# A change to a kernel

A Trainium2 kernel in Tile. Each change is traced through the code before it is run; then its result is given, and at the end why.

## The inputs

From the reference program:

~~~python
D_MODEL = 1024
BATCH = 1
SEQ = 1024
DEPTH = 1
DEC_BATCH = 1
DEC_SEQ = 256
PAST_LEN = 128
D_CONV = D_MODEL
CONV_WIDTH = 3
D_MLSTM = D_MODEL
N_MLSTM_HEADS = 4
HEAD_DIM = D_MLSTM // N_MLSTM_HEADS
CHUNK = 128
N_GATE_SLOTS = 4
D_IN = 4 * D_CONV + 5 * D_MLSTM + N_GATE_SLOTS * N_MLSTM_HEADS + 2 * D_MODEL
EPS = 1e-6
NEG_BIG = -1e30
kernel_name = "hybrid_conv_mlstm_bidir_encoder"
_drawn_inputs = setup_inputs
def setup_inputs(seed: int = 0) -> dict:
    key = jax.random.key(seed)
    ks = jax.random.split(key, 20)
    f32 = jnp.float32
    D = D_MODEL
    nrm = lambda k, shape, s: jax.random.normal(k, shape, f32) * s
    forget_base = 3.0 + jnp.linspace(0.0, 3.0, N_MLSTM_HEADS, dtype=f32)
    b_gates = jnp.stack([
        nrm(ks[0], (DEPTH, N_MLSTM_HEADS), 0.1),
        forget_base + nrm(ks[1], (DEPTH, N_MLSTM_HEADS), 0.1),
        nrm(ks[2], (DEPTH, N_MLSTM_HEADS), 0.1),
        forget_base + nrm(ks[3], (DEPTH, N_MLSTM_HEADS), 0.1),
    ], axis=1)
    return {
        "x_prompt": nrm(ks[4], (BATCH, SEQ, D), 1.0),
        "x_sample": nrm(ks[5], (DEC_BATCH, DEC_SEQ, D), 1.0),
        "c_prompt": nrm(ks[6], (BATCH, D), 1.0),
        "c_sample": nrm(ks[7], (DEC_BATCH, D), 1.0),
        "w_ada": nrm(ks[8], (DEPTH, D, 3 * D), 0.1 * D ** -0.5),
        "b_ada": nrm(ks[9], (DEPTH, 3 * D), 0.02),
        "norm_g": 1.0 + nrm(ks[10], (DEPTH, D), 0.02),
        "w_in": nrm(ks[11], (DEPTH, D, D_IN), D ** -0.5),
        "b_gates": b_gates,
        "conv_w": nrm(ks[12], (DEPTH, CONV_WIDTH, D_CONV), CONV_WIDTH ** -0.5),
        "conv_b": nrm(ks[13], (DEPTH, D_CONV), 0.02),
        "mh_norm_g": 1.0 + nrm(ks[14], (DEPTH, D_MLSTM), 0.02),
        "w_proj_conv": nrm(ks[15], (DEPTH, D_CONV, D), D_CONV ** -0.5),
        "w_proj_mlstm": nrm(ks[16], (DEPTH, D_MLSTM, D), D_MLSTM ** -0.5),
        "w_out": nrm(ks[17], (DEPTH, D, D), D ** -0.5),
        "final_norm_g": 1.0 + nrm(ks[18], (D,), 0.02),
    }
def setup_inputs(seed=0):
    import zlib
    import numpy as np
    out = dict(_drawn_inputs(seed))
    spreads = {}
    factors = {'b_ada': 6.929,
     'norm_g': 8.0,
     'b_gates': 4.101,
     'conv_b': 172.109,
     'mh_norm_g': 200.0,
     'w_proj_mlstm': 3.117,
     'final_norm_g': 22.149}
    for name, (base, spread) in spreads.items():
        noise = np.random.default_rng([zlib.crc32(name.encode()), seed]).standard_normal(out[name].shape)
        drawn = base * np.exp(spread * noise) if base else spread * noise
        out[name] = jnp.asarray(drawn.astype(out[name].dtype))
    for name, factor in factors.items():
        out[name] = (out[name] * factor).astype(out[name].dtype)
    return out
~~~

## The kernel

This version passes the check below. Parts that the changes do not touch are left out, as marked.

~~~python
from contextlib import ExitStack
from itertools import chain
import concourse.bass as bass
import concourse.tile as tile
from concourse import mybir
from concourse.masks import make_identity
from concourse._compat import with_exitstack
F32 = mybir.dt.float32
F32R = mybir.dt.float32r
AF = mybir.ActivationFunctionType
ALU = mybir.AluOpType
DRAM = bass.MemoryType.DRAM
PSUM = bass.MemoryType.PSUM
P = 128
D = 1024
KT = D // P
T0, T1 = 1024, 256
T = T0 + T1
NH = 4
HD = 256
NC = T // P
EPS = 1e-6
NEG = -1e30
QC_F32 = False
OBS = [(0, 384), (384, 256), (640, 384), (1024, 256)]
HBS = [(0, T // 2), (T // 2, T // 2)]
TH2 = T // 2
TQ = T // 4
SEQS = [(0, 8), (8, 2)]
CB, CC, CX, CZ, CQ, CK, CV, CO, CMZ, CGP, CGM = (
    0, 1024, 2048, 3072, 4096, 5120, 6144, 7168, 8192, 9216, 9232)
def fp(ap):
    return ap.bitcast(F32)
@with_exitstack
# ... lines 35 to 40 left out
):
    nc = tc.nc
    V, A, G, PE = nc.vector, nc.scalar, nc.gpsimd, nc.tensor
    dma = nc.sync.dma_start
    def x_rows(c):
        return x_prompt[0, c * P:(c + 1) * P, :] if c < 8 else x_sample[0, (c - 8) * P:(c - 7) * P, :]
    def y_rows(c):
        return y_prompt[0, c * P:(c + 1) * P, :] if c < 8 else y_sample[0, (c - 8) * P:(c - 7) * P, :]
# ... lines 49 to 53 left out
    const = ctx.enter_context(tc.tile_pool(name="const", bufs=1))
    dram = ctx.enter_context(tc.tile_pool(name="dram", bufs=1, space=DRAM))
    pstack = ctx.enter_context(ExitStack())
    misc = [pstack.enter_context(tc.tile_pool(name="psA", bufs=2, space=PSUM))]
    def misc_tile():
        return misc[0].tile([P, 512], F32, tag="misc", name="misc")
    a_dr = dram.tile([P, P], F32, name="a_dr")
    zc_dr = dram.tile([D, T], F32, name="zc_dr")
    gb_dr = dram.tile([2, D], F32, name="gb_dr")
    yc_dr = dram.tile([D, T], F32, name="yc_dr")
    ym_dr = dram.tile([D, T], F32, name="ym_dr")
    og_dr = dram.tile([D, T], F32, name="og_dr")
    th_dr = dram.tile([2 * D, T], F32, name="th_dr")
    h12_dr = dram.tile([D // 2, TH2], F32, name="h12_dr")
    ident = const.tile([P, P], F32, name="ident")
    make_identity(nc, ident[:])
    masks = const.tile([P, 2, P], F32, name="masks")
    G.memset(masks[:], 0.0)
    G.affine_select(out=masks[:, 0, :], in_=masks[:, 0, :], pattern=[[-1, P]], compare_op=ALU.is_ge,
                    fill=NEG, base=0, channel_multiplier=1)
    G.affine_select(out=masks[:, 1, :], in_=masks[:, 1, :], pattern=[[1, P]], compare_op=ALU.is_ge,
                    fill=NEG, base=0, channel_multiplier=-1)
    ones = const.tile([P, P], F32, name="ones")
    G.memset(ones[:], 1.0)
    zero = const.tile([P, 1], F32, name="zero")
    V.memset(zero[:], 0.0)
    RC, RNG, RMH, RCW, RCB, RSH, NR = 0, 16, 24, 32, 56, 64, 80
    r0stack = ctx.enter_context(ExitStack())
    rows = r0stack.enter_context(tc.tile_pool(name="rows", bufs=1, side="right")).tile([P, P], F32, name="rows")
# ... lines 83 to 89 left out
    cols = const.tile([P, P], F32, name="cols")
# ... lines 91 to 94 left out
    mhq = const.tile([P, KT], F32, name="mhq")
    V.tensor_scalar(out=mhq[:], in0=cols[:, RMH:RMH + 8], scalar1=0.25, scalar2=None, op0=ALU.mult)
    cwh = const.tile([P, 32], F32, name="cwh")
    V.tensor_scalar(out=cwh[:], in0=cols[:, RCW:RCW + 32], scalar1=0.5, scalar2=None, op0=ALU.mult)
    b16 = const.tile([16, 1], F32, name="b16")
    dma(b16[:], b_gates.rearrange("a s h -> (a s h)").rearrange("(x o) -> x o", o=1))
    def rsqrt_newton(pool, out, v, n):
        r = pool.tile([P, n], F32, tag="rs_r", name="rs_r")
        t = pool.tile([P, n], F32, tag="rs_t", name="rs_t")
        A.activation(r[:], v, AF.Sqrt, bias=zero[:, 0:1], scale=1.0)
        V.reciprocal(r[:], r[:])
        V.tensor_tensor(out=t[:], in0=r[:], in1=r[:], op=ALU.mult)
        V.tensor_tensor(out=t[:], in0=t[:], in1=v, op=ALU.mult)
        V.tensor_scalar(out=t[:], in0=t[:], scalar1=-0.5, scalar2=1.5, op0=ALU.mult, op1=ALU.add)
        V.tensor_tensor(out=out, in0=t[:], in1=r[:], op=ALU.mult)
    def load_pair(pool, src, ca, cb, bufs):
        raws = []
        for j in range(2):
            raw = pool.tile([P, 4, 2 * P], F32, tag="raw", bufs=bufs, name="raw")
            if cb == ca + P:
                dma(raw[:], src[:, 4 * j:4 * j + 4, ca:ca + 2 * P])
            else:
                dma(raw[:, :, 0:P], src[:, 4 * j:4 * j + 4, ca:ca + P])
                dma(raw[:, :, P:2 * P], src[:, 4 * j:4 * j + 4, cb:cb + P])
            raws.append(raw)
        return raws
    def split_w(pool, src, eng, shape=(P, 4, P)):
        wh = pool.tile(list(shape), F32R, tag="wh", name="wh")
        wl = pool.tile(list(shape), F32R, tag="wl", name="wl")
        A.copy(wh[:], src)
        eng.tensor_tensor(out=wl[:], in0=src, in1=fp(wh[:]), op=ALU.subtract)
        return wh, wl
    s1 = const.tile([P, KT, 2], F32, name="s1")
    shf = const.tile([P, KT, 2], F32, name="shf")
    def quarter(pool, nm):
        return tuple(pool.tile([P, 4, TH2], F32R, name=nm + part) for part in "HL")
    wstack = ctx.enter_context(ExitStack())
    wp = wstack.enter_context(tc.tile_pool(name="wp", bufs=4))
    xstack = ctx.enter_context(ExitStack())
    cp = xstack.enter_context(tc.tile_pool(name="cp", bufs=5))
    xp = xstack.enter_context(tc.tile_pool(name="xp", bufs=17))
    def half(dt=F32):
        return xp.tile([P, TH2], dt, tag="xt", name="half")
    b11, b22, b12, b21 = ([half() for _ in range(4)] for _ in range(4))
    sstack = ctx.enter_context(ExitStack())
    psX = sstack.enter_context(tc.tile_pool(name="psX", bufs=1, space=PSUM))
    def acc2():
        return psX.tile([P, 2, 512], F32, tag="acc", bufs=3, name="accx")
    lo_, hi_ = slice(0, TH2), slice(TH2, T)
    adstack = ctx.enter_context(ExitStack())
    ad = adstack.enter_context(tc.tile_pool(name="ad", bufs=2, side="right"))
    xsstack = ctx.enter_context(ExitStack())
    xs = xsstack.enter_context(tc.tile_pool(name="xs", bufs=2))
    hand = ctx.enter_context(ExitStack())
    hand.enter_context(tc.manual_schedule(engines={e.engine for e in (V, A, G, PE)}))
    was, xin = [], []
    def load_x(c):
        xin.append(xs.tile([P, D], F32, tag="xin", bufs=10, name="xin"))
        dma(xin[c][:], x_rows(c))
    def load_a(n):
        raw = wp.tile([P, KT, P], F32, tag="raw", bufs=3, name="raw")
        dma(raw[:], win[:, :, CGM + n * P:CGM + (n + 1) * P])
        return raw
    def load_ada(kt):
        wa = ad.tile([P, 2 * D], F32, tag="wa", bufs=8, name="wa")
        dma(wa[:], wada[:, kt, 0:2 * D])
        was.append(wa)
    rst = xs.tile([P, NC], F32, bufs=1, name="rst")
    ssq = xs.tile([P, NC], F32, bufs=1, name="ssq")
    junk = [None]
    def squares(cs):
        for c in cs:
            A.activation(junk[0][:], xin[c][:], AF.Square, bias=zero[:, 0:1], scale=1.0, accum_out=ssq[:, c:c + 1])
    def norm(cs, eng):
        n, s = len(cs), slice(cs[0], cs[-1] + 1)
        V.tensor_scalar(out=ssq[:, s], in0=ssq[:, s], scalar1=1.0 / D, scalar2=EPS, op0=ALU.mult, op1=ALU.add)
        rsqrt_newton(xs, rst[:, s], ssq[:, s], n)
        for c in cs:
            eng.tensor_scalar(out=xin[c][:], in0=xin[c][:], scalar1=rst[:, c:c + 1], scalar2=None, op0=ALU.mult)
    def place(cs, kt):
        t0, tn = cs[0] * P, len(cs) * P
        return ((b11, b21), (b12, b22))[t0 // TH2][kt // 4][kt % 4][:, t0 % TH2:t0 % TH2 + tn]
    def turn(cs, kt):
        px = misc_tile()
        for j, c in enumerate(cs):
            PE.transpose(px[:, j * P:(j + 1) * P], xin[c][:, kt * P:(kt + 1) * P], ident[:])
        return px[:, :len(cs) * P]
    def affine(out, in_, kt, smp, act):
        sc, sh = s1[:, kt, smp:smp + 1], shf[:, kt, smp:smp + 1]
        if act:
            A.activation(out, in_, AF.Identity, bias=sh, scale=sc)
        else:
            V.tensor_scalar(out=out, in0=in_, scalar1=sc, scalar2=sh, op0=ALU.mult, op1=ALU.add)
    G0, G1, G2, G3 = range(0, 3), range(3, 5), range(5, 8), range(8, 10)
    for c in range(5):
        load_x(c)
    for kt in range(KT):
        load_ada(kt)
    fills = [load_a(0)]
    for c in range(5, 9):
        load_x(c)
    fills.append(load_a(2))
    cst = ad.tile([P, KT, 4], F32R, bufs=1, name="cst")
    cv_ = cols[:, 0:16].rearrange("p (s k) -> p k s", s=2)
    V.tensor_copy(cst[:, :, 0:2], cv_)
    V.tensor_tensor(out=cst[:, :, 2:4], in0=cv_, in1=fp(cst[:, :, 0:2]), op=ALU.subtract)
    junk[0] = xs.tile([P, D], F32, tag="xin", bufs=10, name="junk")
    pada = [acc2(), acc2()]
    def ada(kt):
        wah = ad.tile([P, D], F32R, tag="wah", name="wah")
        wal = ad.tile([P, D], F32R, tag="wal", name="wal")
        A.copy(wah[:], was[kt][:, D:2 * D])
        V.tensor_tensor(out=wal[:], in0=was[kt][:, D:2 * D], in1=fp(wah[:]), op=ALU.subtract)
        for j in range(2):
            js = slice(j * 512, (j + 1) * 512)
            PE.matmul(pada[0][0:2, j, :], cols[:, kt:kt + 9:8], was[kt][:, js], start=kt == 0, stop=kt == KT - 1)
        for n, w in enumerate((wah, wal)):
            for j in range(2):
                js = slice(j * 512, (j + 1) * 512)
                PE.matmul(pada[1][0:4, j, :], cst[:, kt, :], w[:, js],
                          start=kt == 0 and n == 0, stop=kt == KT - 1 and n == 1)
    for cs in (G0, G1):
        squares(cs)
        norm(cs, V)
    for kt in range(KT):
        (A.copy, V.tensor_copy)[kt % 2](place(G0, kt), turn(G0, kt))
    for kt in range(KT):
        ada(kt)
    mod = ad.tile([4, 2 * D], F32, tag="wa", bufs=8, name="mod")
    pm = misc_tile()
    for h, m in enumerate((2, 4)):
        for j in range(2):
            c0 = h * D + j * 512
            (V.tensor_copy, A.copy)[j](mod[0:m, c0:c0 + 512], pada[h][0:m, j, :])
    for r in range(2 * KT):
        h, k = r // KT, r % KT
        m, o = ((2, 2 * k), (4, 16 + 4 * k))[h]
        PE.transpose(pm[:, o:o + m], mod[0:m, r * P:(r + 1) * P], ident[0:m, 0:m])
    pmc = pm[:, 16:48].rearrange("p (r l s) -> p r l s", l=2, s=2)
    modT = ad.tile([P, KT, 2], F32, bufs=1, name="modT")
    def over(r0):
        return cols[:, r0:r0 + 8].unsqueeze(2).to_broadcast([P, KT, 2])
    V.tensor_tensor(out=modT[:], in0=pmc[:, :, 0, :], in1=over(RSH + 8), op=ALU.add)
    V.tensor_tensor(out=modT[:], in0=pmc[:, :, 1, :], in1=modT[:], op=ALU.add)
    V.scalar_tensor_tensor(out=s1[:], in0=modT[:], scalar=1.0, in1=over(RNG), op0=ALU.add, op1=ALU.mult)
    V.tensor_tensor(out=shf[:], in0=pm[:, 0:16].rearrange("p (r s) -> p r s", s=2), in1=over(RSH), op=ALU.add)
    adstack.close()
    hstack = ctx.enter_context(ExitStack())
    hp = hstack.enter_context(tc.tile_pool(name="hp", bufs=1, side="right"))
    B = {(0, 0): quarter(hp, "b00"), (1, 0): quarter(hp, "b10"), (1, 1): quarter(hp, "b11")}
    def product(w, mv):
        acc = acc2()
        wh, wl = w
        for k in range(4):
            mh, ml = MOV[mv, 0](k), MOV[mv, 1](k)
            for n, (st_, m_) in enumerate(((wh, mh), (wh, ml), (wl, mh))):
                for q in range(2):
                    PE.matmul(acc[:, q, 0:TQ], st_[:, k, :], m_[:, q * TQ:(q + 1) * TQ],
                              start=k == 0 and n == 0, stop=k == 3 and n == 2)
        return acc[:, :, 0:TQ]
    def two(ap):
        return ap.rearrange("p (q t) -> p q t", q=2)
    ring = [None]
    def qtile():
        return ring[0].tile([P, TH2], F32, tag="q", name="q")
    def corner(w1, w2):
        p1 = qtile()[:]
        A.copy(two(p1), product(w1, "b11"))
        return p1, product(w2, "b21")
    def strassen(ca, cb, o11, o21, o12, o22, pre=None):
        r0, r1 = load_pair(wp, win, ca, cb, 3)
        a11, a21 = r0[:, :, 0:P], r0[:, :, P:2 * P]
        a12, a22 = r1[:, :, 0:P], r1[:, :, P:2 * P]
        def comb(x, y, op):
            t = cp.tile([P, 4, P], F32, tag="comb", name="comb")
            V.tensor_tensor(out=t[:], in0=x, in1=y, op=op)
            return t[:]
        def plus(ps, t, dst=None):
            if dst is None:
                dst = qtile()[:]
            V.tensor_tensor(out=two(dst), in0=ps, in1=two(t), op=ALU.add)
            return dst
        def out(o, ps, t):
            o[1](plus(ps, t, o[0]))
# ... lines 279 to 297 left out
    def tanh_half(out, in_):
        A.activation(out, in_, AF.Tanh, bias=zero[:, 0:1], scale=0.5)
    def times_1p(out, th, x):
        V.scalar_tensor_tensor(out=out, in0=th, scalar=1.0, in1=x, op0=ALU.add, op1=ALU.mult)
    def keep(t):
        pass
    def tanh_in(t):
        tanh_half(t, t)
    def save(r, sl):
        def f(t):
            tanh_half(t, t)
            dma(th_dr[r * P:(r + 1) * P, sl], t)
        return f
    def gate_pair(n, pre=None):
        strassen(CGM + n * P, CGM + (n + 1) * P,
                            (None, save(n, lo_)), (None, save(n + 1, lo_)),
                            (None, save(n, hi_)), (None, save(n + 1, hi_)), pre)
    def og_pair(n):
        to = {}
        def first(sl):
            def f(t):
                tanh_half(t, t)
                to[sl.start] = t
            return f
        def second(sl):
            def f(t):
                th = qtile()[:]
                tanh_half(th, t)
                times_1p(th, th, t)
                t = to[sl.start]
                times_1p(t, t, th)
                dma(og_dr[n * P:(n + 1) * P, sl], t)
            return f
        def hi_first(t):
            tanh_half(t, t)
            th = to["z"]
            times_1p(t, t, th)
            dma(og_dr[n * P:(n + 1) * P, hi_], t)
        def hi_second(t):
            th = qtile()[:]
            tanh_half(th, t)
            times_1p(th, th, t)
            to["z"] = th
        strassen(CO + n * P, CMZ + n * P, (None, first(lo_)), (None, second(lo_)),
                            (None, hi_first), (None, hi_second))
    def conv_pairs(j, ab):
        u = ab.tile([P, T], F32, tag="u", name="u")
        cv = ab.tile([P, T], F32, tag="cv", name="cv")
        w0, w1, w2, wb = (cwh[:, 8 * k + j:8 * k + j + 1] for k in range(4))
        def mul_into(dst):
            return lambda t: G.tensor_tensor(out=dst, in0=dst, in1=t, op=ALU.mult)
        strassen(CC + j * P, CX + j * P, (u[:, lo_], keep), (None, mul_into(u[:, lo_])),
                            (None, mul_into(u[:, hi_])), (u[:, hi_], keep))
        V.tensor_scalar(out=cv[:], in0=u[:], scalar1=w1, scalar2=wb, op0=ALU.mult, op1=ALU.add)
# ... lines 352 to 356 left out
        def silu_into(dst):
            def f(t):
                th = qtile()[:]
                tanh_half(th, t)
                times_1p(th, th, t)
                G.tensor_tensor(out=dst, in0=dst, in1=th, op=ALU.mult)
            return f
# ... lines 364 to 367 left out
    def put(pair, src, eng):
        A.copy(pair[0], src)
        eng.tensor_tensor(out=pair[1], in0=src, in1=fp(pair[0]), op=ALU.subtract)
    def sub(out, a, b, eng, op=ALU.subtract):
        eng.tensor_tensor(out=out, in0=a, in1=b, op=op)
    MOV = {}
    for part in range(2):
        MOV["b11", part] = lambda k, part=part: B[0, 0][part][:, k, :]
        MOV["b21", part] = lambda k, part=part: B[1, 0][part][:, k, :]
        MOV["b22", part] = lambda k, part=part: B[1, 1][part][:, k, :]
        MOV["t2", part] = lambda k, part=part: t2t[part][:, k, :]
        MOV["t3", part] = lambda k, part=part: t3t[part][:, k, :]
        MOV["t1", part] = lambda k, part=part: t1t[k][part][:]
        MOV["t4", part] = lambda k, part=part: t4t[k][part][:]
    with tc.tile_pool(name="r1", bufs=8, side="right") as ring[0]:
        def split_a(n):
            return [split_w(wp, fills[n][:, 4 * j:4 * j + 4, :], G) for j in range(2)]
        def fill(n, ps):
            o = qtile()[:]
            V.tensor_tensor(out=two(o), in0=ps, in1=two(pre[n]), op=ALU.add)
            save(n, lo_)(o)
        def first_a(n):
            w = split_a(n)
            p1 = qtile()[:]
            A.copy(two(p1), product(w[0], "b11"))
            pre[2 * n] = p1
            return w[1]
        def second_a(n, w):
            fill(2 * n, product(w, "b21"))
        def high(pair, src):
            A.copy(pair[0], src)
        def low(pair, src, eng):
            eng.tensor_tensor(out=pair[1], in0=src, in1=fp(pair[0]), op=ALU.subtract)
        def part(b, i):
            return b[0][:, i, :], b[1][:, i, :]
        pre = {}
        w0 = split_a(0)
        for i in range(5):
            if i < 4:
                affine(place(G0, i), place(G0, i), i, 0, False)
                affine(place(G1, i), turn(G1, i), i, 0, True)
            if i:
                high(part(B[0, 0], i - 1), b11[i - 1][:])
                low(part(B[0, 0], i - 1), b11[i - 1][:], V)
        ps1 = product(w0[0], "b11")
        squares(G2)
        for i in range(4):
            affine(place(G0, 4 + i), place(G0, 4 + i), 4 + i, 0, False)
            affine(place(G1, 4 + i), turn(G1, 4 + i), 4 + i, 0, False)
            if i == 1:
                norm(G2, V)
        for i in range(4):
            high(part(B[1, 0], i), b21[i][:])
            low(part(B[1, 0], i), b21[i][:], (G, V)[i % 2])
        pre[0] = qtile()[:]
        A.copy(two(pre[0]), ps1)
        load_x(9)
        for i in range(4):
            affine(place(G2, 4 + i), turn(G2, 4 + i), 4 + i, 0, False)
            affine(place(G2, i), turn(G2, i), i, 0, True)
        ps1 = product(w0[1], "b21")
        squares(G3)
        norm(G3, V)
        w1 = first_a(1)
        fill(0, ps1)
        fills.append(load_a(4))
        for i in range(5):
            if i < 4:
                affine(place(G3, 4 + i), turn(G3, 4 + i), 4 + i, 1, False)
                affine(place(G3, i), turn(G3, i), i, 1, True)
                dma(h12_dr[i * P:(i + 1) * P, :], b12[i][:])
            if i:
                high(part(B[1, 1], i - 1), b22[i - 1][:])
                low(part(B[1, 1], i - 1), b22[i - 1][:], (V, G)[i % 2])
        xsstack.close()
        sp = sstack.enter_context(tc.tile_pool(name="sp", bufs=1))
        t2t, t3t = quarter(sp, "t2"), quarter(sp, "t3")
        fills.append(load_a(6))
        second_a(1, w1)
        x2, x3, x1, x4 = b11, b22, b12, b21
        w2 = first_a(2)
        for i in range(5):
            if i < 4:
                sub(x3[i][:], b22[i][:], b12[i][:], V)
                sub(x1[i][:], b12[i][:], b11[i][:], V)
                sub(x2[i][:], x3[i][:], b11[i][:], V, ALU.add)
                high(part(t2t, i), x2[i][:])
            if i:
                low(part(t2t, i - 1), x2[i - 1][:], V)
        second_a(2, w2)
        second_a(3, first_a(3))
        for i in range(4):
            sub(x4[i][:], b21[i][:], x2[i][:], G)
        for i in range(4):
            high(part(t3t, i), x3[i][:])
            low(part(t3t, i), x3[i][:], V)
        hand.close()
        t1t, t4t = [], []
        for dst, src, eng in ((t1t, x1, G), (t4t, x4, V)):
            for i in range(4):
                h, l = half(F32R), half(F32R)
                put((h[:], l[:]), src[i][:], eng)
                dst.append((h, l))
        for n in range(0, 16, 2):
            gate_pair(n, pre.get(n))
        for n in range(KT):
            og_pair(n)
    with tc.tile_pool(name="r2", bufs=5, side="right") as ring[0], \
            tc.tile_pool(name="ab", bufs=1, side="right") as ab:
        for j in range(KT):
            conv_pairs(j, ab)
    sstack.close()
    xstack.close()
    pstack.close()
    hp2 = hstack.enter_context(tc.tile_pool(name="hp2", bufs=1, side="right"))
    B[0, 1] = quarter(hp2, "b01")
    with tc.tile_pool(name="hr", bufs=4, side="right") as hr:
        for i in range(4):
            r = hr.tile([P, TH2], F32, tag="r", name="r")
# ... lines 487 to 489 left out
    misc[0] = bstack.enter_context(tc.tile_pool(name="psB", bufs=3, space=PSUM))
    psM = bstack.enter_context(tc.tile_pool(name="psM", bufs=1, space=PSUM))
    def acc_tile():
        return psM.tile([P, 512], F32, tag="acc", bufs=2, name="acc")
    TQS = [(q * TQ, TQ) for q in range(4)]
    def proj_t(ws, q, m=P):
        full = acc_tile()
        acc = full[0:m]
        for kt in range(KT):
            wh, wl = ws[kt // 4]
            bh, bl = (t[:, kt % 4, (q % 2) * TQ:(q % 2 + 1) * TQ] for t in B[kt // 4, q // 2])
            k = kt % 4
            PE.matmul(acc[:, :TQ], wh[:, k, :], bh, start=kt == 0, stop=False)
            PE.matmul(acc[:, :TQ], wh[:, k, :], bl, start=False, stop=False)
            PE.matmul(acc[:, :TQ], wl[:, k, :], bh, start=False, stop=kt == KT - 1)
        return acc
    def load_w2(col):
        raws = load_pair(wp, win, col, col + P, 3)
        for nb in range(2):
            yield [split_w(wp, r[:, :, nb * P:(nb + 1) * P], G) for r in raws]
    gcol = const.tile([P, 4, 2, NH, NC], F32, name="gcol")
    decay = const.tile([P, 2, NH, NC], F32, name="decay")
    HC = NH * NC
    def gates():
        gt = gpool
        graw = gt.tile([P, KT, 16], F32, name="graw")
        dma(graw[:], win[:, :, CGP:CGP + 16])
        gh = gt.tile([P, KT, 16], F32R, name="gh")
        gl = gt.tile([P, KT, 16], F32R, name="gl")
        V.tensor_copy(gh[:], graw[:])
        V.tensor_tensor(out=gl[:], in0=graw[:], in1=fp(gh[:]), op=ALU.subtract)
        gw = [(gh[:, 0:4, :], gl[:, 0:4, :]), (gh[:, 4:8, :], gl[:, 4:8, :])]
        gr = gt.tile([16, T], F32, name="gr")
# ... lines 523 to 526 left out
        def small(nm):
            return gt.tile([P, 2, HC], F32, name=nm)
# ... lines 529 to 536 left out
        V.scalar_tensor_tensor(out=e[:], in0=f[:], scalar=-1.0, in1=f[:], op0=ALU.mult, op1=ALU.min)
        A.activation(e[:], e[:], AF.Exp, bias=zero[:, 0:1], scale=1.0)
        V.tensor_scalar(out=s[:], in0=e[:], scalar1=2.0, scalar2=None, op0=ALU.add)
        V.reciprocal(s[:], s[:])
        V.tensor_tensor(out=s[:], in0=s[:], in1=e[:], op=ALU.mult)
        V.tensor_tensor(out=z[:], in0=s[:], in1=s[:], op=ALU.mult)
        V.tensor_scalar(out=q[:], in0=z[:], scalar1=1.0 / 15.0, scalar2=None, op0=ALU.mult)
        for k in (13, 11, 9, 7, 5, 3):
            V.scalar_tensor_tensor(out=q[:], in0=q[:], scalar=1.0 / k, in1=z[:], op0=ALU.add, op1=ALU.mult)
        V.scalar_tensor_tensor(out=q[:], in0=q[:], scalar=1.0, in1=s[:], op0=ALU.add, op1=ALU.mult)
        V.tensor_scalar(out=f[:], in0=f[:], scalar1=0.0, scalar2=None, op0=ALU.min)
        V.scalar_tensor_tensor(out=f[:], in0=q[:], scalar=-2.0, in1=f[:], op0=ALU.mult, op1=ALU.add)
        yield
        tri = gt.tile([P, 2, P], F32, name="tri")
# ... lines 551 to 559 left out
        bl = gt.tile([1, 2, HC], F32, name="bl")
        V.tensor_copy(bl[:].rearrange("p d x -> p (d x)"), pl[0:1, 0:2 * HC])
        ac = gt.tile([P, P], F32, name="ac")
        V.memset(ac[:], 0.0)
        acv = ac[:].rearrange("p (d x) -> p d x", d=2)[:, :, 0:HC]
        V.tensor_tensor(out=acv, in0=i_[:], in1=b[:], op=ALU.subtract)
        pa = misc_tile()
        PE.transpose(pa[:, 0:P], ac[:], ident[:])
        ar = gt.tile([P, P], F32, name="ar")
        V.tensor_copy(ar[:], pa[:, 0:P])
        dma(a_dr[:], ar[:])
        cm = gt.tile([P, P], F32, name="cm")
        V.tensor_tensor_scan(out=cm[0:64, :], data0=ar[0:64, :], data1=ar[0:64, :], initial=-3e38,
                             op0=ALU.max, op1=ALU.max)
        V.tensor_tensor_scan(out=cm[64:P, ::-1], data0=ar[64:P, ::-1], data1=ar[64:P, ::-1], initial=-3e38,
                             op0=ALU.max, op1=ALU.max)
        pc = misc_tile()
        PE.transpose(pc[:, 0:P], cm[:], ident[:])
        am = gt.tile([P, 1], F32, name="am")
# ... lines 579 to 583 left out
        st2 = gt.tile([1, 2, 2, HC], F32, name="st2")
        amr = gt.tile([1, 2, HC], F32, name="amr")
        V.tensor_copy(amr[:], pm_[0:1, 0:P].rearrange("p (d x) -> p d x", d=2)[:, :, 0:HC])
        sm = gt.tile([1, 2, HC], F32, name="sm")
        V.tensor_tensor(out=sm[:], in0=amr[:], in1=bl[:], op=ALU.add)
        d0 = gt.tile([1, 2, HC], F32, name="d0")
        d1 = gt.tile([1, 2, HC], F32, name="d1")
        V.memset(d0[:], NEG)
        V.memset(d1[:], 0.0)
        def hc(t, d):
            return t[:, d].rearrange("p (h c) -> p h c", c=NC)
        for (c0, n) in SEQS:
# ... lines 596 to 598 left out
        V.tensor_tensor_scan(out=st2[:, 0, 0, :], data0=d0[:, 0, :], data1=d1[:, 0, :], initial=0.0,
                             op0=ALU.add, op1=ALU.max)
        V.tensor_tensor_scan(out=st2[:, 0, 1, ::-1], data0=d0[:, 1, ::-1], data1=d1[:, 1, ::-1], initial=0.0,
                             op0=ALU.add, op1=ALU.max)
        V.tensor_tensor(out=st2[:, 1], in0=st2[:, 0], in1=amr[:], op=ALU.max)
        pbc = misc_tile()
        PE.matmul(pbc[:, 0:4 * HC], ones[0:1, :], st2[:].rearrange("p a d x -> p (a d x)"), start=True, stop=True)
        mg = gt.tile([P, 2, 2, HC], F32, name="mg")
        V.tensor_copy(mg[:].rearrange("p a d x -> p (a d x)"), pbc[:, 0:4 * HC])
        Gm = small("gG")
        V.tensor_tensor(out=Gm[:], in0=pc[:, 0:P].rearrange("p (d x) -> p d x", d=2)[:, :, 0:HC], in1=mg[:, 0],
                        op=ALU.max)
        def kind(k):
            return gcol[:, k].rearrange("p d h c -> p d (h c)")
        V.tensor_scalar(out=kind(0), in0=Gm[:], scalar1=-1.0, scalar2=None, op0=ALU.mult)
        V.tensor_tensor(out=kind(1), in0=mg[:, 0], in1=Gm[:], op=ALU.subtract)
        V.tensor_tensor(out=kind(2), in0=b[:], in1=Gm[:], op=ALU.add)
        V.tensor_tensor(out=kind(3), in0=acv, in1=mg[:, 1], op=ALU.subtract)
        dv = decay[:].rearrange("p d h c -> p d (h c)")
        V.tensor_tensor(out=dv, in0=mg[:, 0], in1=mg[:, 1], op=ALU.subtract)
# ... lines 619 to 622 left out
    qkv = mstack.enter_context(tc.tile_pool(name="qkv", bufs=1))
    vNs = []
    for d in range(2):
        vN = qkv.tile([P, NC, HD + 2], F32, name=f"vN{d}")
# ... lines 627 to 630 left out
    vp = mstack.enter_context(tc.tile_pool(name="vp", bufs=2))
    qcb = qkv.tile([P, NC, HD + 2], F32, name="qcb")
    ssqm = qkv.tile([P, NC], F32, name="ssqm")
    rstm = qkv.tile([P, NC], F32, name="rstm")
    qT = qkv.tile([P, 2, T], F32, name="qT")
    kTs = [qkv.tile([P, 2, T], F32, name=f"kT{d}") for d in range(2)]
    def split(pool, src, tag, shape, bufs=2, leng=V):
        H = pool.tile(shape, F32R, tag=tag + "H", bufs=bufs, name=tag + "H")
        L = pool.tile(shape, F32R, tag=tag + "L", bufs=bufs, name=tag + "L")
        A.copy(H[:], src)
        leng.tensor_tensor(out=L[:], in0=src, in1=fp(H[:]), op=ALU.subtract)
        return H, L
    def proj_qk(h, col, scale, dst):
        for nb, ws in enumerate(load_w2(col + h * HD)):
            for q, (t0, tn) in enumerate(TQS):
                acc = proj_t(ws, q)
                if scale is None:
                    A.copy(dst[:, nb, t0:t0 + tn], acc[:, :tn])
                else:
                    A.activation(dst[:, nb, t0:t0 + tn], acc[:, :tn], AF.Copy, bias=0.0, scale=scale)
                yield
    def proj_v(h):
        vN = vNs[h % 2]
        pend = []
        def turn(nb, l, vt):
            for j0, jn in ((0, 3), (3, 2)):
                pv = misc_tile()
                for j in range(jn):
                    PE.transpose(pv[:, j * P:(j + 1) * P], vt[:, (j0 + j) * P:(j0 + j + 1) * P], ident[:])
                c = 5 * l + j0
                V.tensor_copy(vN[:, c:c + jn, nb * P:(nb + 1) * P],
                              pv[:, :jn * P].rearrange("p (c d) -> p c d", d=P))
        for nb, ws in enumerate(load_w2(CV + h * HD)):
            for l in range(2):
                vt = vp.tile([P, TH2], F32, tag="vt", name="vt")
# ... lines 666 to 677 left out
    Cbuf = qkv.tile([P, 2, HD + 2], F32, name="Cbuf")
    def mlstm(h):
        Cs = {}
        vN, kT = vNs[h % 2], kTs[h % 2]
        def q_state(c, dst):
            tsl = slice(c * P, (c + 1) * P)
            pq = psM.tile([P, 512], F32, tag="qc", bufs=1, name="pq")
# ... lines 685 to 687 left out
            else:
                qH, qL = split(mp_, qT[:, :, tsl], "q", [P, 2, P], leng=G)
                CH, CL = Cs["H"], Cs["L"]
# ... lines 691 to 695 left out
        def prep(d, c):
# ... lines 697 to 702 left out
            wkH = mp_.tile([P, HD], F32R, tag="wkH", name="wkH")
            wkL = mp_.tile([P, HD], F32R, tag="wkL", name="wkL")
# ... lines 705 to 711 left out
        def state(d, c, first):
# ... lines 713 to 715 left out
            pu = psM.tile([P, 2, 512], F32, tag="u", bufs=1, name="pu")
# ... lines 717 to 721 left out
            C = Cbuf
# ... lines 723 to 730 left out
        for (c0, n) in SEQS:
# ... lines 732 to 737 left out
        def chunk_pair(c0, n, g):
            abc = abcs.pop(0)
            den = mp_.tile([P, 2, 2], F32, tag="den", name="den")
            r = mp_.tile([P, 2, 2], F32, tag="r", name="r")
            aw = mp_.tile([P, 2, 2], F32, tag="aw", name="aw")
            t = mp_.tile([P, 2, 2], F32, tag="tq", name="tq")
            qcf = mp_.tile([P, 2, HD + 2], F32, tag="qcf", name="qcf")
# ... lines 745 to 773 left out
            def tail1(j):
                Pt = mp_.tile([P, P], F32, tag="Pt", name="Pt")
                A.activation(Pt[:], abc[:, 0, j, :], AF.Copy, bias=0.0, scale=r[:, j, 0:1])
                V.scalar_tensor_tensor(out=Pt[:], in0=abc[:, 1, j, :], scalar=r[:, j, 1:2], in1=Pt[:],
                                       op0=ALU.mult, op1=ALU.add)
                pT = misc_tile()
                PE.transpose(pT[:, 0:P], Pt[:], ident[:])
                Ps[j] = mp_.tile([P, P], F32, tag="Ps", name="Ps")
                A.copy(Ps[j][:], pT[:, 0:P])
# ... lines 783 to 796 left out
            def both():
                tail1(1)
                tail2(0)
            return [lambda: tail1(0), both, lambda: tail2(1)]
        def load_abc(g):
            abc = mp_.tile([P, 2, 2, P], F32, tag="abc", name="abc")
            dma(abc[:], a_rows[:, h * NC + g:h * NC + g + 2, :].partition_broadcast(P))
            G.tensor_tensor(out=abc[:], in0=abc[:], in1=masks[:].unsqueeze(2).to_broadcast([P, 2, 2, P]), op=ALU.add)
            abcs.append(abc)
# ... lines 806 to 808 left out
        for (c0, n) in SEQS:
# ... lines 810 to 827 left out
    def mlstm_out(h, tbs):
        vN = vNs[h % 2]
        c0, c1 = tbs[0][0] // P, (tbs[-1][0] + tbs[-1][1]) // P
        sv, rv = ssqm[:, c0:c1], rstm[:, c0:c1]
        V.tensor_scalar(out=sv, in0=sv, scalar1=1.0 / HD, scalar2=EPS, op0=ALU.mult, op1=ALU.add)
# ... lines 833 to 835 left out
        for (t0, tn) in tbs:
            for db in range(2):
                mh = mhq[:, 2 * h + db:2 * h + db + 1]
                r0 = h * HD + db * P
                og = vp.tile([P, 512], F32, tag="vt", name="og")
# ... lines 841 to 848 left out
    def load_y(src, t0):
        v = src[:].rearrange("(k p) t -> p k t", p=P)
        res = []
        for k in range(0, KT, 2):
            yH, yL = (yp.tile([P, 2, TH2], F32R, tag="y", name="y") for _ in range(2))
            raw = yr.tile([P, 2, TH2], F32, tag="yraw", name="yraw")
            dma(raw[:], v[:, k:k + 2, t0:t0 + TH2])
            A.copy(yH[:], raw[:])
            V.tensor_tensor(out=yL[:], in0=raw[:], in1=fp(yH[:]), op=ALU.subtract)
            res.append((yH, yL))
        return res
# ... lines 860 to 874 left out
    def zc_units():
        gacc = [kTs[0][:, s, 0:D] for s in range(2)]
        for (t0, tn) in HBS:
            y = load_y(yc_dr, t0)
            for n, q, acc in proj_y(wpc, y, acc_tile):
                if q == 0:
                    th = yp.tile([P, TH2], F32, tag="th", bufs=2, name="th")
# ... lines 882 to 887 left out
                if t0 == 0 and q == 1:
                    wg = wp.tile([P, 4, 2 * P], F32, tag="raw", bufs=3, name="wg")
# ... lines 890 to 900 left out
    def gate_row():
        gacc = [kTs[0][:, s, 0:D] for s in range(2)]
        for j in range(2):
            js = slice(j * 512, (j + 1) * 512)
            bg = yr.tile([1, 512], F32, tag="bg", bufs=1, name="bg")
            dma(bg[:], b_ada[0:1, 2 * D + j * 512:2 * D + (j + 1) * 512])
            for s in range(2):
                pg = misc_tile()
                PE.matmul(pg[0:1, :], ones[:, 0:1], gacc[s][:, js], start=True, stop=True)
                gr = yr.tile([1, 512], F32, tag="gr", bufs=1, name="gr")
# ... lines 911 to 914 left out
    def drain(it):
        for _ in it:
            pass
    def proj_by_quarter(col, scale, dst, qs):
        ws2 = list(load_w2(col))
        for q in qs:
            t0, tn = TQS[q]
            for nb in range(2):
                yield
                acc = proj_t(ws2[nb], q)
                A.activation(dst[:, nb, t0:t0 + tn], acc[:, :tn], AF.Copy, bias=0.0, scale=scale)
    gstack = ctx.enter_context(ExitStack())
    gpool = gstack.enter_context(tc.tile_pool(name="gt", bufs=1))
# ... lines 928 to 932 left out
    mp_ = mstack.enter_context(tc.tile_pool(name="ml", bufs=2))
    out = iter(())
    for h in range(NH):
# ... lines 936 to 940 left out
        else:
            hstack.close()
            yp = ctx.enter_context(tc.tile_pool(name="yp", bufs=13, side="right"))
            yr = mstack.enter_context(tc.tile_pool(name="yr", bufs=1, side="right"))
# ... lines 945 to 970 left out
    psD = ctx.enter_context(tc.tile_pool(name="psD", bufs=8, space=PSUM))
    wo_p = ctx.enter_context(tc.tile_pool(name="wo", bufs=2))
    ep = ctx.enter_context(tc.tile_pool(name="ep", bufs=2))
    mgp = ctx.enter_context(tc.tile_pool(name="mgp", bufs=1))
    gbc = [mgp.tile([P, D], F32, name=f"gbc{s}") for s in range(2)]
    fng = mgp.tile([P, D], F32, name="fng")
    yr = ctx.enter_context(tc.tile_pool(name="yr2", bufs=1))
    def acc_d():
        return psD.tile([P, 512], F32, tag="acc", name="accd")
    def merge(t0, y, mH, mL):
        for n, q, acc in proj_y(wpm, y, acc_d):
            if q == 0:
                th = yp.tile([P, TH2], F32, tag="th", bufs=2, name="th")
                zc = ep.tile([P, TH2], F32, tag="zc", name="zc")
                dma(th[:], th_dr[D + n * P:D + (n + 1) * P, t0:t0 + TH2])
                dma(zc[:], zc_dr[n * P:(n + 1) * P, t0:t0 + TH2])
            qs = slice(q * TQ, (q + 1) * TQ)
            times_1p(th[:, qs], th[:, qs], acc[:, :TQ])
            V.tensor_tensor(out=th[:, qs], in0=th[:, qs], in1=zc[:, qs], op=ALU.add)
            A.copy(mH[:, n, qs], th[:, qs])
            V.tensor_tensor(out=mL[:, n, qs], in0=th[:, qs], in1=fp(mH[:, n, qs]), op=ALU.subtract)
    def finish(c0, j0, nch, mH, mL):
        ob = mgp.tile([P, 5, D], F32, tag="ob", name="ob")
        ssq = ep.tile([P, 5, 4], F32, tag="ssq", name="ssq")
        rst = ep.tile([P, 5], F32, tag="rst", name="rst")
        for j in range(nch):
            dma(ob[:, j, :], x_rows(c0 + j0 + j))
        for n4 in range(4):
            ns = slice(n4 * 256, (n4 + 1) * 256)
            pd = [acc_d()[:, :2 * P] for _ in range(nch)]
            for half in range(2):
                raw = wp.tile([P, 4, 2 * P], F32, tag="raw", bufs=3, name="raw")
# ... lines 1003 to 1012 left out
            for j in range(nch):
                smp = 0 if c0 + j0 + j < 8 else 1
                t = ep.tile([P, 2 * P], F32, tag="t", name="t")
# ... lines 1016 to 1019 left out
        V.tensor_tensor(out=ssq[:, :nch, 0:2], in0=ssq[:, :nch, 0:2], in1=ssq[:, :nch, 2:4], op=ALU.add)
        V.tensor_tensor(out=rst[:, :nch], in0=ssq[:, :nch, 0], in1=ssq[:, :nch, 1], op=ALU.add)
        V.tensor_scalar(out=rst[:, :nch], in0=rst[:, :nch], scalar1=1.0 / D, scalar2=EPS, op0=ALU.mult, op1=ALU.add)
        rs = ep.tile([P, 5], F32, tag="rs", name="rs")
# ... lines 1024 to 1032 left out
    for ib, (t0, tn) in enumerate(HBS):
        mH = mgp.tile([P, KT, TH2], F32R, tag="mH", name="mH")
        mL = mgp.tile([P, KT, TH2], F32R, tag="mL", name="mL")
# ... lines 1036 to 1042 left out
_INS = ['x_prompt', 'x_sample', 'c_prompt', 'c_sample', 'w_ada', 'b_ada', 'norm_g', 'w_in', 'b_gates',
        'conv_w', 'conv_b', 'mh_norm_g', 'w_proj_conv', 'w_proj_mlstm', 'w_out', 'final_norm_g']
_OUTS = [((1, 1024, 1024), 'float32'), ((1, 256, 1024), 'float32')]
def kernel(**inputs):
# ... lines 1047 to 1053 left out
    for name in _INS:
        a = _np.ascontiguousarray(inputs[name])
        arrays[f"in_{name}_dram"] = a
        args.append(nc.dram_tensor(f"in_{name}_dram", a.shape, _mybir.dt.from_np(a.dtype), kind="ExternalInput").ap())
    for i, (shape, dtype) in enumerate(_OUTS):
        dt = _mybir.dt.from_np(_np.dtype(dtype))
        args.append(nc.dram_tensor(f"out_{i}_dram", shape, dt, kind="ExternalOutput").ap())
# ... lines 1061 to 1065 left out
~~~

## The check

Each version is built for the chip and then run in the instruction-level simulator with its race detector on. The run must end, and the outputs must be finite and agree with the reference within bounds. A version can fail by a data race, a semaphore race, a deadlock, NaN or inf, wrong values, a read of memory that it has not written, or a refusal by the build. The simulator fills memory that was never written with NaN and refuses most reads of bytes that still belong to an earlier tile. Tile gives a tile its slot at its first write; tiles of one tag take their slots in the order in which the code first writes them, while other ready work may be reordered; a deadlock over slots is found when the kernel is built. The race detector takes semaphore waits and drains, with what follows from them, as order. Queue order serves between TensorE's matmuls and transposes, except in the row-tile case below; on another engine it does not order a compute instruction's write after an earlier compute instruction's read, whatever the distance. It also counts as data races, when nothing orders them, two engines on one PSUM bank and 32-partition quadrant, reads included; two matmuls from different row tiles of one tiling mode into one bank and quadrant; and two Pool instructions in which different Q7 cores both read or both write the same 16 partitions, the cores being counted from each operand's start partition. A wait on an engine's compute instruction covers its earlier compute instructions. Most reads of SBUF or PSUM bytes last written under another tensor's name are refused, padding included.

## Change 1, to the kernel above

~~~diff
--- before.py
+++ after.py
@@ -146,7 +146,7 @@
     xsstack = ctx.enter_context(ExitStack())
     xs = xsstack.enter_context(tc.tile_pool(name="xs", bufs=2))
     hand = ctx.enter_context(ExitStack())
-    hand.enter_context(tc.manual_schedule(engines={e.engine for e in (V, A, G, PE)}))
+    hand.enter_context(tc.manual_schedule(engines={e.engine for e in (V, A, G, PE, nc.sync)}))
     was, xin = [], []
     def load_x(c):
         xin.append(xs.tile([P, D], F32, tag="xin", bufs=10, name="xin"))
@@ -155,8 +155,10 @@
         raw = wp.tile([P, KT, P], F32, tag="raw", bufs=3, name="raw")
         dma(raw[:], win[:, :, CGM + n * P:CGM + (n + 1) * P])
         return raw
+    def split_a(n):
+        return [split_w(wp, fills[n][:, 4 * j:4 * j + 4, :], G) for j in range(2)]
     def load_ada(kt):
-        wa = ad.tile([P, 2 * D], F32, tag="wa", bufs=8, name="wa")
+        wa = ad.tile([P, 2 * D], F32, tag="wa", bufs=5, name="wa")
         dma(wa[:], wada[:, kt, 0:2 * D])
         was.append(wa)
     rst = xs.tile([P, NC], F32, bufs=1, name="rst")
@@ -174,8 +176,9 @@
     def place(cs, kt):
         t0, tn = cs[0] * P, len(cs) * P
         return ((b11, b21), (b12, b22))[t0 // TH2][kt // 4][kt % 4][:, t0 % TH2:t0 % TH2 + tn]
-    def turn(cs, kt):
-        px = misc_tile()
+    def turn(cs, kt, px=None):
+        if px is None:
+            px = misc_tile()
         for j, c in enumerate(cs):
             PE.transpose(px[:, j * P:(j + 1) * P], xin[c][:, kt * P:(kt + 1) * P], ident[:])
         return px[:, :len(cs) * P]
@@ -193,26 +196,39 @@
     fills = [load_a(0)]
     for c in range(5, 9):
         load_x(c)
-    fills.append(load_a(2))
     cst = ad.tile([P, KT, 4], F32R, bufs=1, name="cst")
     cv_ = cols[:, 0:16].rearrange("p (s k) -> p k s", s=2)
     V.tensor_copy(cst[:, :, 0:2], cv_)
     V.tensor_tensor(out=cst[:, :, 2:4], in0=cv_, in1=fp(cst[:, :, 0:2]), op=ALU.subtract)
     junk[0] = xs.tile([P, D], F32, tag="xin", bufs=10, name="junk")
     pada = [acc2(), acc2()]
+    cz4 = ad.tile([P, KT, 4], F32, bufs=1, name="cz4")
+    G.memset(cz4[:], 0.0)
+    V.tensor_copy(cz4[:, :, 0:2], cv_)
     def ada(kt):
-        wah = ad.tile([P, D], F32R, tag="wah", name="wah")
-        wal = ad.tile([P, D], F32R, tag="wal", name="wal")
-        A.copy(wah[:], was[kt][:, D:2 * D])
-        V.tensor_tensor(out=wal[:], in0=was[kt][:, D:2 * D], in1=fp(wah[:]), op=ALU.subtract)
-        for j in range(2):
-            js = slice(j * 512, (j + 1) * 512)
-            PE.matmul(pada[0][0:2, j, :], cols[:, kt:kt + 9:8], was[kt][:, js], start=kt == 0, stop=kt == KT - 1)
-        for n, w in enumerate((wah, wal)):
+        split = [kt < 6, True]
+        parts = [None, None]
+        for h in range(2):
+            if split[h]:
+                hs = slice(h * D, (h + 1) * D)
+                wah = ad.tile([P, D], F32R, tag=f"wah{h}", name="wah")
+                wal = ad.tile([P, D], F32R, tag=f"wal{h}", name="wal")
+                A.copy(wah[:], was[kt][:, hs])
+                (G, V)[h].tensor_tensor(out=wal[:], in0=was[kt][:, hs], in1=fp(wah[:]), op=ALU.subtract)
+                parts[h] = wah, wal
+        for h in range(2):
             for j in range(2):
                 js = slice(j * 512, (j + 1) * 512)
-                PE.matmul(pada[1][0:4, j, :], cst[:, kt, :], w[:, js],
-                          start=kt == 0 and n == 0, stop=kt == KT - 1 and n == 1)
+                if not split[h]:
+                    PE.matmul(pada[h][0:4, j, :], cz4[:, kt, :], was[kt][:, h * D + j * 512:h * D + (j + 1) * 512],
+                              start=kt == 0, stop=kt == KT - 1)
+        for n in range(2):
+            for h in (1, 0):
+                for j in range(2):
+                    js = slice(j * 512, (j + 1) * 512)
+                    if split[h]:
+                        PE.matmul(pada[h][0:4, j, :], cst[:, kt, :], parts[h][n][:, js],
+                                  start=kt == 0 and n == 0, stop=kt == KT - 1 and n == 1)
     for cs in (G0, G1):
         squares(cs)
         norm(cs, V)
@@ -220,24 +236,25 @@
         (A.copy, V.tensor_copy)[kt % 2](place(G0, kt), turn(G0, kt))
     for kt in range(KT):
         ada(kt)
-    mod = ad.tile([4, 2 * D], F32, tag="wa", bufs=8, name="mod")
+    w0 = split_a(0)
+    squares((5,))
+    mod = ad.tile([4, 2 * D], F32, tag="wa", bufs=5, name="mod")
     pm = misc_tile()
-    for h, m in enumerate((2, 4)):
+    for h in range(2):
         for j in range(2):
             c0 = h * D + j * 512
-            (V.tensor_copy, A.copy)[j](mod[0:m, c0:c0 + 512], pada[h][0:m, j, :])
+            (V.tensor_copy, A.copy)[j](mod[:, c0:c0 + 512], pada[h][0:4, j, :])
     for r in range(2 * KT):
-        h, k = r // KT, r % KT
-        m, o = ((2, 2 * k), (4, 16 + 4 * k))[h]
-        PE.transpose(pm[:, o:o + m], mod[0:m, r * P:(r + 1) * P], ident[0:m, 0:m])
-    pmc = pm[:, 16:48].rearrange("p (r l s) -> p r l s", l=2, s=2)
-    modT = ad.tile([P, KT, 2], F32, bufs=1, name="modT")
-    def over(r0):
-        return cols[:, r0:r0 + 8].unsqueeze(2).to_broadcast([P, KT, 2])
-    V.tensor_tensor(out=modT[:], in0=pmc[:, :, 0, :], in1=over(RSH + 8), op=ALU.add)
-    V.tensor_tensor(out=modT[:], in0=pmc[:, :, 1, :], in1=modT[:], op=ALU.add)
-    V.scalar_tensor_tensor(out=s1[:], in0=modT[:], scalar=1.0, in1=over(RNG), op0=ALU.add, op1=ALU.mult)
-    V.tensor_tensor(out=shf[:], in0=pm[:, 0:16].rearrange("p (r s) -> p r s", s=2), in1=over(RSH), op=ALU.add)
+        PE.transpose(pm[:, 4 * r:4 * r + 4], mod[:, r * P:(r + 1) * P], ident[0:4, 0:4])
+    pmc = pm[:, 0:64].rearrange("p (h r l s) -> p h r l s", h=2, l=2, s=2)
+    squares((6,))
+    modT = ad.tile([P, 2, KT, 2], F32, bufs=1, name="modT")
+    bias = cols[:, RSH:RSH + 16].rearrange("p (h k) -> p h k", h=2).unsqueeze(3).to_broadcast([P, 2, KT, 2])
+    V.tensor_tensor(out=modT[:], in0=pmc[:, :, :, 0, :], in1=bias, op=ALU.add)
+    V.tensor_tensor(out=modT[:], in0=pmc[:, :, :, 1, :], in1=modT[:], op=ALU.add)
+    V.scalar_tensor_tensor(out=s1[:], in0=modT[:, 1], scalar=1.0,
+                           in1=cols[:, RNG:RNG + 8].unsqueeze(2).to_broadcast([P, KT, 2]), op0=ALU.add, op1=ALU.mult)
+    V.tensor_copy(shf[:], modT[:, 0])
     adstack.close()
     hstack = ctx.enter_context(ExitStack())
     hp = hstack.enter_context(tc.tile_pool(name="hp", bufs=1, side="right"))
@@ -380,18 +397,10 @@
         MOV["t1", part] = lambda k, part=part: t1t[k][part][:]
         MOV["t4", part] = lambda k, part=part: t4t[k][part][:]
     with tc.tile_pool(name="r1", bufs=8, side="right") as ring[0]:
-        def split_a(n):
-            return [split_w(wp, fills[n][:, 4 * j:4 * j + 4, :], G) for j in range(2)]
         def fill(n, ps):
             o = qtile()[:]
             V.tensor_tensor(out=two(o), in0=ps, in1=two(pre[n]), op=ALU.add)
             save(n, lo_)(o)
-        def first_a(n):
-            w = split_a(n)
-            p1 = qtile()[:]
-            A.copy(two(p1), product(w[0], "b11"))
-            pre[2 * n] = p1
-            return w[1]
         def second_a(n, w):
             fill(2 * n, product(w, "b21"))
         def high(pair, src):
@@ -401,51 +410,59 @@
         def part(b, i):
             return b[0][:, i, :], b[1][:, i, :]
         pre = {}
-        w0 = split_a(0)
-        for i in range(5):
-            if i < 4:
-                affine(place(G0, i), place(G0, i), i, 0, False)
-                affine(place(G1, i), turn(G1, i), i, 0, True)
+        load_x(9)
+        fills.extend(load_a(n) for n in (2, 4, 6))
+        t3s = [acc2(), acc2()]
+        pb21 = [t3s[i // 2][:, i % 2, 0:2 * P] for i in range(4)]
+        for i in range(4):
+            affine(place(G0, i), place(G0, i), i, 0, False)
+            affine(place(G1, i), turn(G1, i), i, 0, True)
             if i:
                 high(part(B[0, 0], i - 1), b11[i - 1][:])
-                low(part(B[0, 0], i - 1), b11[i - 1][:], V)
+        high(part(B[0, 0], 3), b11[3][:])
+        for i in range(4):
+            turn(G1, 4 + i, pb21[i])
+        for i in range(4):
+            low(part(B[0, 0], i), b11[i][:], V)
+        squares((7,))
         ps1 = product(w0[0], "b11")
-        squares(G2)
+        w1 = split_a(1)
         for i in range(4):
             affine(place(G0, 4 + i), place(G0, 4 + i), 4 + i, 0, False)
-            affine(place(G1, 4 + i), turn(G1, 4 + i), 4 + i, 0, False)
-            if i == 1:
-                norm(G2, V)
+            affine(place(G1, 4 + i), pb21[i], 4 + i, 0, False)
+        norm(G2, V)
         for i in range(4):
             high(part(B[1, 0], i), b21[i][:])
             low(part(B[1, 0], i), b21[i][:], (G, V)[i % 2])
         pre[0] = qtile()[:]
         A.copy(two(pre[0]), ps1)
-        load_x(9)
+        ps1 = product(w1[0], "b11")
+        squares(G3)
         for i in range(4):
             affine(place(G2, 4 + i), turn(G2, 4 + i), 4 + i, 0, False)
             affine(place(G2, i), turn(G2, i), i, 0, True)
+        pre[2] = qtile()[:]
+        A.copy(two(pre[2]), ps1)
         ps1 = product(w0[1], "b21")
-        squares(G3)
         norm(G3, V)
-        w1 = first_a(1)
-        fill(0, ps1)
-        fills.append(load_a(4))
-        for i in range(5):
-            if i < 4:
-                affine(place(G3, 4 + i), turn(G3, 4 + i), 4 + i, 1, False)
-                affine(place(G3, i), turn(G3, i), i, 1, True)
-                dma(h12_dr[i * P:(i + 1) * P, :], b12[i][:])
+        for i in range(4):
+            affine(place(G3, 4 + i), turn(G3, 4 + i), 4 + i, 1, True)
             if i:
                 high(part(B[1, 1], i - 1), b22[i - 1][:])
-                low(part(B[1, 1], i - 1), b22[i - 1][:], (V, G)[i % 2])
+        high(part(B[1, 1], 3), b22[3][:])
+        for i in range(4):
+            affine(place(G3, i), turn(G3, i), i, 1, False)
+            dma(h12_dr[i * P:(i + 1) * P, :], b12[i][:])
+        for i in range(4):
+            low(part(B[1, 1], i), b22[i][:], (V, G)[i % 2])
+        ps2 = product(w1[1], "b21")
+        fill(0, ps1)
+        w2 = split_a(2)
         xsstack.close()
         sp = sstack.enter_context(tc.tile_pool(name="sp", bufs=1))
         t2t, t3t = quarter(sp, "t2"), quarter(sp, "t3")
-        fills.append(load_a(6))
-        second_a(1, w1)
         x2, x3, x1, x4 = b11, b22, b12, b21
-        w2 = first_a(2)
+        ps1 = product(w2[0], "b11")
         for i in range(5):
             if i < 4:
                 sub(x3[i][:], b22[i][:], b12[i][:], V)
@@ -454,8 +471,15 @@
                 high(part(t2t, i), x2[i][:])
             if i:
                 low(part(t2t, i - 1), x2[i - 1][:], V)
+            if i == 0:
+                fill(2, ps2)
+                pre[4] = qtile()[:]
+                A.copy(two(pre[4]), ps1)
+        w2 = w2[1]
         second_a(2, w2)
-        second_a(3, first_a(3))
+        w3 = split_a(3)
+        pre[6], ps1 = corner(*w3)
+        fill(6, ps1)
         for i in range(4):
             sub(x4[i][:], b21[i][:], x2[i][:], G)
         for i in range(4):
~~~

### Trace

1. Hunks in order.
 - `manual_schedule` gains `nc.sync`, so the SP DMAs inside `hand` keep code order.
 - `split_a` moves up. Tag `wa` goes from 8 to 5 buffers (8 KiB each).
 - `turn` takes an optional PSUM destination.
 - `load_a(2)` leaves the early list. `cz4` [P,8,4] is new. `ada` splits both halves into tags `wah0/wal0/wah1/wal1`, except half 0 at kt 6 and 7.
 - `w0 = split_a(0)`, `squares((5,))` and `squares((6,))` move up. `mod` has 4 rows in both halves, `pm` uses 64 columns, and `modT` is [P,2,8,2].
 - In the r1 block: `load_x(9)` and the fills come first, `t3s` takes two `acc` tiles, and the products, copies, squares and norms are reordered.
 - At the end: `fill(2)` and `pre[4]` move inside the t2 loop, and `corner(*w3)` replaces `first_a(3)`.

2. Arithmetic of `ada`. For kt 0..5 both halves use `cst` (hi s0, s1, lo s0, s1) against wah and wal, into `pada[h][0:4, j, :]`. Start is at kt 0, n 0 for each h and j, which are four separate banks. For kt 6 and 7, half 0 uses `cz4`, whose columns 2:4 are zero from `G.memset` and 0:2 come from `cv_`. It adds c·w to rows 0:2 and zero to rows 2:4. Stop comes at kt 7 through the unsplit branch. Half 1 stops at kt 7, n 1. No bank gets a second start, so the sums are whole.

3. Transposes of `mod`: r runs 0..15 and writes `pm[:, 4r:4r+4]`, so 0:64 is all written. `pmc` as (h r l s) with r = 8 matches. `bias` covers RSH..RSH+15, with h = 0 the shift and h = 1 the scale, as the old `over(RSH)` and `over(RSH + 8)` did. `modT[:, 1]` feeds `s1` and `modT[:, 0]` feeds `shf`. Each V instruction has at most one PSUM tensor input. Does anything read `mod` rows that are unwritten? `mod[:, c0:c0+512]` copies all 4 rows of both halves, which closes it.

4. Space in `ad`: before, 8·8 + 4·4 = 80 KiB; after, 5·8 + 8·4 = 72 KiB plus small tiles. It shrinks.

5. PSUM `acc`, 3 buffers. The sequence is pada1, pada0, t3s0, t3s1, P(w0[0]), P(w1[0]), P(w0[1]), P(w1[1]), P(w2[0]), P(w2[1]), and then corner's two.
 - t3s1 and P(w0[0]) need the pada tiles, released by the `mod` copies.
 - P(w1[0]) needs t3s0 and P(w0[1]) needs t3s1. Both are read by `affine(place(G1, 4 + i), pb21[i], ...)`, which is earlier in code.
 - P(w1[1]) needs P(w0[0]), released by the copy into `pre[0]`.
 - P(w2[0]) needs P(w1[0]), released by the copy into `pre[2]`.
 - P(w2[1]) needs P(w0[1]), released by `fill(0, ps1)`.
 - Corner's two need P(w1[1]) and P(w2[0]), released by `fill(2, ps2)` and the `pre[4]` copy.
 Every release precedes its need. The Trainium skill's PSUM page makes one bank and quadrant exclusive between engines. `pb21[i]` and `pb21[i+1]` lie in separate 2 KiB banks, and Tile tracks each bank within the tensor.

6. Tags `wh` and `wl`, 4 buffers: split_a(0) and split_a(1) fill them. split_a(2) needs w0[0] and w0[1], whose products are already issued. split_a(3) needs w1, used by P(w1[0]) and P(w1[1]). Closed. `raw`, 3 buffers: load_a(6) is the fourth and needs fills[0], read by `split_a(0)` earlier. `q`, 8 buffers: pre0, pre2, o0, o2, pre4, o4, pre6, o6 make exactly eight.

7. Data order in the r1 block. G3's `4 + i` rows go to `b22`, and `high(part(B[1, 1], i - 1))` follows them. The b12 part is complete before `dma(h12_dr...)`. Squares for 5, 6 and 7 all precede `norm(G2, V)`. Squares for 8 and 9 precede `norm(G3, V)`, and x9 is loaded before both. `fill(2, ps2)` reads `pre[2]`, which has been written. These values hold.

8. SP order is now binding. The printed calls run load_x(0..4), load_ada(0..7), load_a(0), load_x(5..8). Tag `wa` has 5 slots, so load_ada(0..4) take them and load_ada(5) needs was[0] released. The readers of was[0] are in `ada(0)`: `A.copy(wah[:], was[kt][:, hs])` and the subtracts on G and V. Therefore load_ada(5) comes after A's copies of `ada(0)`, and load_x(5) stands behind load_ada(5..7) on SP.

9. Can A reach `ada(0)` first? A is manual too. Its order is `squares(G0)`, its square root, `squares(G1)`, its square root, the copies of `turn(G0, kt)`, then `ada(0)`. The inputs of those are x0..x4, all ahead of load_ada(5), so the data does not block them.

10. Tag `xin`, however, also carries `junk[0] = xs.tile([P, D], F32, tag="xin", bufs=10, name="junk")`. Its first write is the `A.activation(junk[0][:], xin[c][:], ...)` of `squares(G0)`. In code order this tag's first writes are x0..x4, x5..x8, then junk. Is a free slot enough? There are 10 buffers for 10 tiles, so capacity is not short. But tiles of one tag get their first writes in code order, so junk's must follow that of x8.

11. The cycle by hand: `squares(G0)` on A waits for the first write of x5..x8. load_x(5) waits on SP behind load_ada(5). load_ada(5) waits for was[0]'s slot. That slot waits for `ada(0)` on A, and `ada(0)` is behind `squares(G0)` on A. It closes with no free choice left, since both A and SP are in the manual set.

12. Was the old code clear of this? With 8 `wa` buffers all eight load_ada calls had slots at once, and SP was not manual. load_x(5..8) waited on nothing from `ada`. The cycle comes from this change, through the smaller `wa` and the fixed SP order together.

13. Other slot edges: `mod` is the ninth `wa` tile and needs was[3], read in `ada(3)`, so it is fine. load_x(9) needs a released x tile, and x0 is last read by `turn(G0, 7)`, so it is fine.

14. Weighing: arithmetic, PSUM rotation, weight slots and ring slots all close. The one fault found is the slot cycle of steps 8 to 11. It would be met at build time, before any value is computed. The doubt is whether the tag order holds junk back while a tenth slot is free. By the stated order of first writes it does, so the forecast is a deadlock over slots.

Verdict before the run: it deadlocks (chance of passing: 36 in 100).

### Result

The version deadlocked.

~~~text
DeadlockException: Deadlock detected!
Tile wa_170 (needed by I-171, InstDMACopy from kernel.py::162) is waiting for a slot of tag 'wa' (without tag= or offset=, a tile's tag is its name) of pool 'ad' (bufs=5); all of that tag's slots are held by wa_160, wa_162, wa_164, wa_166, wa_168.
If the tiles on a line above must be live at the same time, raise bufs= for their tag or give some of them another tag.
  line 1085, in kernel: with _tile.TileContext(nc) as tc:
~~~

## Trying a fix

Steps 8 to 11 found it. `wa_170` is `load_ada(5)`, whose copy is I-171. The holders `wa_160` to `wa_168` are `load_ada(0)` to `load_ada(4)`, with `bufs=5`. Giving `junk` its own tag cuts the cycle and keeps the change's five buffers and SP order.

~~~diff
--- before.py
+++ after.py
@@ -150,5 +150,5 @@
     was, xin = [], []
     def load_x(c):
-        xin.append(xs.tile([P, D], F32, tag="xin", bufs=10, name="xin"))
+        xin.append(xs.tile([P, D], F32, tag="xin", bufs=9, name="xin"))
         dma(xin[c][:], x_rows(c))
     def load_a(n):
@@ -201,5 +201,5 @@
     V.tensor_copy(cst[:, :, 0:2], cv_)
     V.tensor_tensor(out=cst[:, :, 2:4], in0=cv_, in1=fp(cst[:, :, 0:2]), op=ALU.subtract)
-    junk[0] = xs.tile([P, D], F32, tag="xin", bufs=10, name="junk")
+    junk[0] = xs.tile([P, D], F32, tag="junk", bufs=1, name="junk")
     pada = [acc2(), acc2()]
     cz4 = ad.tile([P, KT, 4], F32, bufs=1, name="cz4")
~~~

The first `squares(G0)` no longer follows the first write of x8, so A reaches `ada(0)` and frees `was[0]`. Nine `xin` buffers plus one `junk` still take 40 KiB. The tenth x tile, from `load_x(9)`, takes a slot that G0's last `turn` freed before `ada`. PSUM, `raw`, `wh` and `q` rotations close in code order. What remains is a hidden race or a fault resting on left-out lines; passing is likely. Chance of passing: 84 in 100.

The patched version passed the check.

The run confirms that the build now finds an order and that the outputs agree with the reference; the patched version was not run on a chip. The patch cures the fault. It keeps the five `wa` buffers, the SP order and the space total, and gives up only that `junk` and the x tiles can use each other's slots. `mod` also shares tag `wa` with loads, but follows all eight and needs no mending. The two edits were run together, so neither is proven alone.

## Why change 1 failed

The rule that decides the case comes from the stated behaviour of the check: tiles of one tag are first written in the order in which the code writes them, even where a slot is free. In the kernel before the change, eight `wa` slots and an SP outside the manual set protected the tag that `junk` shared with the x tiles.

On a chip. The build stops while the instructions are being ordered, so no program exists and nothing reaches a chip.

The trace in hindsight. The forecast of the trace was right, and steps 8 to 11 decided it. Recounted: 64 + 16 = 80 KiB and 40 + 32 = 72 KiB in `ad`, eight `q` tiles, and `mod` as the ninth `wa` tile needing `was[3]`.

The deadlock, and its end once `junk` left the tag, bear out the reading in step 14: the order of first writes within a tag holds `junk` back even with a slot free. The patched version keeps the PSUM, weight and ring rotations of steps 5 and 6 and passes, which agrees with their closure in the simulator. No deciding step rested on left-out lines.

To carry over. When a change fixes the order of a DMA queue, or cuts the buffers of a tag loaded on a queue of fixed order, trace each load that must wait for a slot and list the loads queued behind it. Include waits that come only from the order of first writes in a shared tag, such as a scratch tile sharing the tag of loaded tiles, even where the slot count is enough.
